# A change to a kernel

A Trainium2 kernel in raw Bass. Each change is traced through the code before it is run; then its result is given, and at the end why.

## The inputs

From the reference program:

~~~python
D_MODEL = 2048
BATCH = 1
SEQ = 256
DEPTH = 1
DEC_BATCH = 8
DEC_SEQ = 4
PAST_LEN = 256
PAGE_SIZE = 128
A_WIDTH = D_MODEL
A_GROUPS = 8
A_GROUP_DIM = A_WIDTH // A_GROUPS
CHUNK = 128
N_HEADS = 16
KV_HEADS = 4
HEAD_DIM = 128
Q_PER_KV = N_HEADS // KV_HEADS
ROPE_DIM = HEAD_DIM // 4
ROPE_THETA = 500000.0
CMP_BLOCK = 32
SLC_BLOCK = 64
CMP_PER_SLC = SLC_BLOCK // CMP_BLOCK
N_SELECT = 8
WINDOW = 512
Q_BLOCK = 128
SCALE = HEAD_DIM ** -0.5
N_GROUPS = 4
EXPERTS_PER_GROUP = 8
N_EXPERTS = N_GROUPS * EXPERTS_PER_GROUP
TOP_K_IN_GROUP = 2
EXPERT_DIM = 256
EPS = 1e-6
NEG = -1e30
FORCE_BONUS = 1e4
Q_COLS = N_HEADS * HEAD_DIM
KV_COLS = KV_HEADS * HEAD_DIM
IN_COLS = 2 * A_WIDTH + Q_COLS + 6 * KV_COLS + 3 * N_HEADS + 2 * D_MODEL
kernel_name = 'hybrid_gmlp_nsa_hmoe_step'
~~~

The reference program's inputs, by name, type and shape:

~~~text
x_prompt: float32 [1, 256, 2048]
x_sample: float32 [8, 4, 2048]
cache_k_cmp: float32 [1, 20, 128, 4, 128]
cache_v_cmp: float32 [1, 20, 128, 4, 128]
cache_k_slc: float32 [1, 20, 128, 4, 128]
cache_v_slc: float32 [1, 20, 128, 4, 128]
state_k_win: float32 [1, 8, 256, 4, 128]
state_v_win: float32 [1, 8, 256, 4, 128]
page_table: int32 [8, 2]
g_mix: float32 [1, 2048]
w_in: float32 [1, 2048, 13360]
a_ln_g: float32 [1, 2048]
a_ln_b: float32 [1, 2048]
a_w_s: float32 [1, 8, 128, 128]
a_b_s: float32 [1, 8, 128]
cmp_pe_k: float32 [1, 32, 128]
cmp_w1_k: float32 [1, 32, 128, 128]
cmp_w2_k: float32 [1, 128, 128]
cmp_pe_v: float32 [1, 32, 128]
cmp_w1_v: float32 [1, 32, 128, 128]
cmp_w2_v: float32 [1, 128, 128]
w_pa: float32 [1, 2048, 2048]
w_pb: float32 [1, 2048, 2048]
w_o: float32 [1, 2048, 2048]
g_ffn: float32 [1, 2048]
w_rg: float32 [1, 2048, 4]
b_rg: float32 [1, 4]
w_re: float32 [1, 2048, 32]
b_re: float32 [1, 32]
w_gate: float32 [1, 32, 2048, 256]
w_up: float32 [1, 32, 2048, 256]
w_down: float32 [1, 32, 256, 2048]
g_final: float32 [2048]
~~~

## The kernel

This version passes the check below. Parts that the changes do not touch are left out, as marked.

~~~python
from contextlib import ExitStack
import numpy as np
import concourse.bass as bass
from concourse import mybir
F32 = mybir.dt.float32
F32R = mybir.dt.float32r
I32 = mybir.dt.int32
U32 = mybir.dt.uint32
ALU = mybir.AluOpType
ACT = mybir.ActivationFunctionType
AX_X = mybir.AxisListType.X
ds = bass.ds
P = 128
D = 2048
KT = D // P
SEQ, DB, DT = 256, 8, 4
NS = DB * DT
TOK = SEQ + NS
ROWS = (P, P, NS)
NH, KVH, GQ, HD = 16, 4, 4, 128
RD, HALF = 32, 16
PAST = 256
PAGES = DB * PAST // P
CB = 32
NSEQ = DB + 1
NCB = PAST // CB
SCALE = float(HD) ** -0.5
EPS = 1e-6
NEG = -1e30
AG = 8
NG, EPG = 4, 8
NE = NG * EPG
ED = 256
CAP = 64
MAXCH = -(-TOK // CAP)
NOVF = 2 * TOK // CAP
NITEM = NE + NOVF
NOWHERE = 1 << 20
# ... lines 39 to 50 left out
def constants():
    f = np.float32
    c = np.zeros((P, CW), f)
    def put(name, a):
        o, w = CONSTS[name]
        a = np.asarray(a, f).reshape(a.shape[0], -1)
        c[:a.shape[0], o:o + w] = a
    r = np.arange(P)
    put("ident", np.eye(P))
    put("before", (r[:, None] < r[None, :]))
    put("ones", np.ones((P, P)))
    put("pmask", np.concatenate([np.zeros((P, P)), np.where(r[None, :] <= r[:, None], 0, NEG)], 1))
    ends = (np.arange(NCB) + 1) * CB - 1
    put("cmask", np.stack([np.where(ends[None] <= (r + q * P)[:, None], 0, NEG) for q in range(2)], 1))
    av = np.ones((P, 3))
    av[:CB - 1, 0] = 0
    put("anyvalid", av)
    row_t = np.arange(NH * DT) % DT
    k = np.arange(NS)
    put("smask", np.where((k // DT)[None, None] == np.arange(DB)[None, :, None],
                          np.where((k % DT)[None, None] <= row_t[:, None, None], 0, NEG), NEG))
# ... lines 72 to 84 left out
    put("iota32", np.tile(np.arange(NE), (P, 1)))
    put("base32", np.tile(np.arange(NE) * CAP, (P, 1)))
    put("iota8", np.tile(np.arange(8), (P, 1)))
    put("ovf_no", np.tile(np.repeat(np.arange(NOVF), NE), (P, 1)))
# ... lines 89 to 92 left out
def bcast(ap, shape):
    return ap.broadcast_to(shape)
class Chain:
    def __init__(self, eng, sem):
        self.eng, self.sem, self.n, self.lead = eng, sem, 0, None
    def value(self):
        return self.n if self.lead is None else self.lead + self.n
    def link(self, ins):
        ins.then_inc(self.sem, 1)
        self.n += 1
        self.eng.wait_ge(self.sem, self.value())
def apart(eng, sem, value, passed):
    if not (isinstance(value, int) and value <= 0):
        eng.wait_ge(sem, value)
        eng.sem_inc(passed, 1)
def loop(eng, chain, count, body, last=False):
    start = chain.n if chain else 0
    body(0)
    if chain:
        per = chain.n - start
        chain.n = start
    with eng.Fori(1, count - last) as i:
        if chain and per:
            chain.lead = i * per
        body(i)
    if chain:
        assert chain.n == start + per
        chain.lead = None
        chain.n = start + per * (count - last)
    if last:
        body(count - 1)
def after(eng, sem, value):
    if not (isinstance(value, int) and value <= 0):
        eng.wait_ge(sem, value)
# ... lines 127 to 129 left out
def build(nc, a, outs, cap_debug=None):
    (y_prompt, y_sample, o_kcp, o_vcp, o_ksp, o_vsp, o_kwp, o_vwp,
     o_kcs, o_vcs, o_kss, o_vss, o_kws, o_vws, o_vchunk) = outs
    with ExitStack() as ctx:
        def sb(name, shape, dt=F32):
            return ctx.enter_context(nc.sbuf_tensor(name, shape, dt))
# ... lines 136 to 139 left out
        slot_d = nc.dram_tensor("slot_d", (NITEM * CAP, 2), I32, kind="Internal").ap()
# ... lines 141 to 151 left out
        qT = mem[:, Q0:Q0 + KT * TOK].rearrange("p (k t) -> p k t", k=KT)
        v_tok = mem[:, U0:U0 + 3 * D].rearrange("p (t c) -> p t c", t=3)
        uT = mem[:, U0 + 3 * D:K0].rearrange("p (k t) -> p k t", k=KT)
        kv = mem[:, K0:W0].rearrange("p (t c) -> p t c", t=3)
# ... lines 156 to 159 left out
        vx = mem[:, U0 + 4096:U0 + 8192].rearrange("p (b t c) -> p b t c", b=2, t=4)
# ... lines 161 to 189 left out
        kT = sb("kT", [P, 2, KVH, TOK])
        hidcT = sb("hidcT", [P, 2, NSEQ * KVH * NCB])
        kcT = sb("kcT", [P, NSEQ * KVH * NCB])
# ... lines 193 to 196 left out
        gbr = sb("gbr", [P, 3, NH, 3])
        gsm = sb("gsm", [NH * DT, DB, 3])
        att = xt[:].rearrange("p t d -> p (t d)")
        page_rows = att[:, 0:1024].rearrange("p (b c) -> p b c", b=2)
        rtmp = att[:, 1024:1024 + 48 * HALF].rearrange("p (k c) -> p k c", k=4)
# ... lines 202 to 210 stand in the diff
        hidc_st = att[:, 5472:5472 + KVH * NCB]
# ... lines 212 to 218 stand in the diff
        hid = kT[:].rearrange("p b h t -> p (b h t)")[0:CAP, KT * CAP + ED:KT * CAP + 2 * ED]
        hidT = sb("hidT", [P, 2, 2 * CAP + P - CAP], F32R)
        sig = kT[:].rearrange("p b h t -> p (b h t)")[:, 0:4 * TOK].rearrange("p (a c t) -> p a c t", a=2, c=2)
        wbr = att[:, 4096:4096 + KT * 48].rearrange("p (k c) -> p k c", k=KT)
        wr = sb("wr", [P, KT, NG + NE])
        rb = sb("rb", [P, NG + NE])
        lg = sb("lg", [P, 3, NG + NE])
        g8 = sb("g8", [P, 3, 8])
        mx8 = sb("mx8", [P, 3, 8])
# ... lines 228 to 242 stand in the diff
        ovf_cmp = kT[:].rearrange("p b h t -> p (b h t)")[:, 0:NOVF * NE].rearrange("p (o e) -> p o e", o=NOVF)
# ... lines 244 to 250 stand in the diff
            o, w = CONSTS[name]
# ... lines 252 to 257 stand in the diff
                  "stores_a stores_g stores_s "
                  "w_in0 w_in1 w_in2 w_in3 w_used "
                  "act_chain dve_chain pe_passed dve_passed pool_passed sp_passed "
                  "squares rstd_sq normed tp_full tp_free "
# ... lines 262 to 268 stand in the diff
                  "ids_ready slots_rdy xg_in xt_done xgh_done xgT_ready hg_done hid_done ht_done hidTh_done hidT_ready "
                  "y_act y_dve y_out piece_in0 piece_in1 piece_in2 piece_in3 piece_in4 piece_in5 hi_done lo_done piece_used "
                  "idx_ready out_idx_ready g_ffn_in o_idx o_xg o_w o_xt o_xgh o_xgT o_hg o_hid o_ht o_hidTh o_hidT o_hi o_lo o_used o_ya o_free o_yout "
                  "x2_done fin_sq fin_ready init_done dve_init kxT_full").split():
# ... lines 273 to 291 left out
        def _(sp):
            def load_x():
                for t in range(2):
                    sp.dma_start(xt[:, t, :], a["x_prompt"][0, t * P:(t + 1) * P, :]).then_inc(s.x_in, 16)
                sp.dma_start(xt[0:NS, 2, :], a["x_sample"].rearrange("b t d -> (b t) d")).then_inc(s.x_in, 16)
            load_x()
            def load(it, u, src, col):
# ... lines 299 to 301 left out
                sp.dma_start(ring[:, u], src[:, 8 * h:8 * h + 8, ds(col, 256)]).then_inc(w_sems[u], 16)
            def stream(first, count, src, col0):
                def body(it):
                    for u in range(4):
                        load(it, u, src, (it - first) * 512 + (col0 + 256 * (u // 2)))
# ... lines 307 to 328 left out
            def load_piece(e, q, done):
                if q < 4:
                    st = staging[q].rearrange("p (k c) -> p k c", k=4)
# ... lines 332 to 341 left out
            def experts(j):
                for b in range(2):
                    e = j * 2 + b
                    for q in range(6):
                        last = isinstance(e, int) and e == NE - 1
# ... lines 347 to 369 left out
            for t in range(3):
                sp.wait_ge(s.fin_ready, t + 1)
                dst = y_prompt[0, t * P:(t + 1) * P, :] if t < 2 else y_sample.rearrange("b t d -> (b t) d")
                sp.dma_start(dst, fin[t][0:ROWS[t]]).then_inc(s.stores_s, 16)
            sp.wait_ge(s.stores_s, 48)
            sp.wait_ge(s.stores_a, 16 * N_STORES_A)
# ... lines 376 to 385 stand in the diff
            pool.wait_ge(s.normed, 3)
            for n, cache in enumerate(("cache_k_cmp", "cache_v_cmp")):
                rows = a[cache].rearrange("l n t h d -> t (l n) (h d)")
# ... lines 389 to 401 left out
            def sequences(i):
                for b in range(2):
                    apart(pool, s.kxT_full, i * 8 + 4 * (b - 1), s.pool_passed)
                    apart(pool, s.tpv_done, i * 2 + (b - 1), s.pool_passed)
                    for u in range(2):
                        page = pool.value_load(ptab[0:1, ds(i * 4 + (2 * b + u), 1)], min_val=0, max_val=a["cache_k_slc"].shape[1] - 1)
                        pool.dma_start(kx[:, b, u], ks[:, ds(page, 1)].rearrange("p a c -> p (a c)")).then_inc(kvx_sems[b], 16)
                        pool.dma_start(vx[:, b, u], vs[:, ds(page, 1)].rearrange("p a c -> p (a c)")).then_inc(kvx_sems[b], 16)
                    pool.dma_start(kx[:, b, 2:4], kw[:, ds(i * 2 + b, 1)].rearrange("p a u c -> p (a u) c")).then_inc(kvx_sems[b], 16)
                    pool.dma_start(vx[:, b, 2:4], vw[:, ds(i * 2 + b, 1)].rearrange("p a u c -> p (a u) c")).then_inc(kvx_sems[b], 16)
            loop(pool, None, DB // 2, sequences)
            pool.wait_ge(s.tpv_done, DB)
# ... lines 414 to 417 left out
            for b in range(DB):
                r = slice(DT * b, DT * b + DT)
                pool.dma_start(wss_raw[r, :, r], a["a_w_s"][0, :, 0:DT, 0:DT].rearrange("g i j -> i g j")).then_inc(s.ws_in, 16)
            for t in range(2):
                pool.dma_start(sbias[:, :, t * P:(t + 1) * P], a["a_b_s"][0].partition_broadcast(P)).then_inc(s.ln_in, 16)
            for b in range(DB):
                pool.dma_start(sbias[:, :, SEQ + DT * b:SEQ + DT * b + DT], a["a_b_s"][0, :, 0:DT].partition_broadcast(P)).then_inc(s.ln_in, 16)
            pool.dma_start(ln_g, a["a_ln_g"][0].partition_broadcast(P)).then_inc(s.ln_in, 16)
            pool.dma_start(ln_b, a["a_ln_b"][0].partition_broadcast(P)).then_inc(s.ln_in, 16)
            pool.wait_ge(s.ws_in, 16 * (1 + DB))
            nc.gpsimd.affine_select(out=ws_raw, in_=ws_raw, compare_op=ALU.is_ge, fill=0.0, base=0,
                                    pattern=[[0, AG], [-1, P]], channel_multiplier=1).then_inc(s.ws_masked, 1)
            nc.gpsimd.affine_select(out=wss_raw, in_=wss_raw, compare_op=ALU.is_ge, fill=0.0, base=0,
                                    pattern=[[0, AG], [-1, NS]], channel_multiplier=1).then_inc(s.ws_masked, 1)
# ... lines 432 to 486 left out
        def _(act):
            ch = Chain(act, s.act_chain)
            A = nc.scalar.activation
# ... lines 490 to 500 left out
            def sum_squares(which, t, wait_sem, value):
# ... lines 502 to 504 left out
                A(squares_at[which][0:ROWS[t]], xt[0:ROWS[t], t, :], ACT.Square, accum_out=ss[0:ROWS[t], t:t + 1]).then_inc(s.squares, 1)
# ... lines 506 to 510 left out
            A(rstd[:], ss[:], ACT.Sqrt, bias=epsb[:, 0:1], scale=1.0 / D).then_inc(s.rstd_sq, 1)
            act.wait_ge(s.normed, 3)
            act.dma_start(wbr, w_view[:, :, C_BR:C_BR + 48]).then_inc(s.wbr_in, 16)
            def kv_even(i):
                act.wait_ge(s.w_used, chunk_done(i, 0))
                nc.scalar.copy(kv[:, 0:2, ds(i * 512, 256)], ps[:, 0:2, 0:256])
                nc.scalar.copy(kv[0:NS, 2, ds(i * 512, 256)], ps[0:NS, 2, 0:256]).then_inc(s.kv_ev_act, 1)
# ... lines 518 to 520 left out
            for t in range(3):
                r = ROWS[t]
                for c, src in enumerate((1, 2, 0)):
                    A(gbr[0:r, t, :, c], ps[0:r, 6, t * 48:(t + 1) * 48].rearrange("p (h c) -> p h c", c=3)[:, :, src], ACT.Sigmoid).then_inc(s.br_done, 1)
            act.wait_ge(s.roped, 1)
            for br, (op, os) in enumerate(((o_kcp, o_kcs), (o_vcp, o_vcs), (o_ksp, o_kss), (o_vsp, o_vss), (o_kwp, None), (o_vwp, None))):
                act.dma_start(op[0, 0].rearrange("(t p) h d -> p t (h d)", p=P), kv[:, 0:2, br * KVC:(br + 1) * KVC]).then_inc(s.stores_a, 16)
                if os is not None:
                    act.dma_start(os[0].rearrange("b t h d -> (b t) (h d)"), kv[0:NS, 2, br * KVC:(br + 1) * KVC]).then_inc(s.stores_a, 16)
                else:
                    dst = (o_kws, o_vws)[br - 4]
                    for b in range(DB):
                        act.dma_start(dst[0, b, PAST - DT:PAST].rearrange("t h d -> t (h d)"),
                                      kv[b * DT:(b + 1) * DT, 2, br * KVC:(br + 1) * KVC]).then_inc(s.stores_a, 16)
            act.wait_ge(s.gates_done, 1)
            act.dma_start(gate_d, gbr[0:NS, 2].rearrange("p h c -> p (h c)")).then_inc(s.gate_out, 16)
            act.wait_ge(s.gate_out, 16)
            for h in range(NH):
                act.dma_start(gsm[h * DT:(h + 1) * DT], gate_d.rearrange("(b t) (h c) -> t b h c", t=DT, c=3)[:, :, h, :]).then_inc(s.gate_in, 16)
            for n in range(2):
# ... lines 541 to 543 left out
                src = ps[:, n, 0:288].rearrange("p (s g h k) -> p s g h k", s=NSEQ, g=2, h=KVH)
                dst = hidcT[:, n].rearrange("p (s h g k) -> p s g h k", s=NSEQ, g=2, h=KVH)
                A(dst[:, :, 0], src[:, :, 0], ACT.Gelu_apprx_tanh)
                A(dst[:, :, 1], src[:, :, 1], ACT.Gelu_apprx_tanh).then_inc(s.cmp_hid, 1)
            def q_even(i):
# ... lines 549 to 574 stand in the diff
                    for h in (0, 2):
                        act.wait_ge(s.kxT_full, n * 4 + (h + 1))
# ... lines 577 to 587 stand in the diff
                    act.wait_ge(s.w_used, chunk_done(i + IT_V, b))
                    A(v_tok[:, 0:2, ds(i * 512 + b * 256, 256)], ps[:, 3 * b:3 * b + 2, 0:256], ACT.Gelu_apprx_tanh)
                    A(v_tok[0:NS, 2, ds(i * 512 + b * 256, 256)], ps[0:NS, 3 * b + 2, 0:256], ACT.Gelu_apprx_tanh).then_inc(s.v_ev, 1)
            loop(act, None, V_IT, v_act)
            act.wait_ge(s.rstd_sq, 2)
            A(rstd[:], mv[:, :, 1], ACT.Sqrt, bias=epsb[:, 0:1]).then_inc(s.rstd_sq, 1)
            act.wait_ge(s.v_ready, 1)
            act.dma_start(o_vchunk[0].rearrange("b t c -> (b t) c"), v_tok[0:NS, 2, :]).then_inc(s.stores_a, 16)
            def u_act(i):
                for b in range(2):
                    act.wait_ge(s.w_used, chunk_done(i + IT_U, b))
                    A(uT[:, ds(i * 4 + 2 * b, 2), :], ps[:, 3 * b:3 * b + 2, 0:TOK], ACT.Gelu_apprx_tanh).then_inc(s.u_ev, 1)
            loop(act, None, U_IT, u_act)
            def m_act(c):
                for half in range(2):
# ... lines 603 to 605 left out
                    A(sig[:, half], ps[:, 0:2, 0:TOK], ACT.Sigmoid).then_inc(s.m_ev_act, 1)
# ... lines 607 to 610 left out
            A(rstd[:], ss[:], ACT.Sqrt, bias=epsb[:, 0:1], scale=1.0 / D).then_inc(s.rstd_sq, 1)
# ... lines 612 to 615 left out
            for t in range(3):
                A(g8[:, t, 0:NG], lg[:, t, 0:NG], ACT.Exp, bias=rs[:, 0, t:t + 1], accum_out=rs[:, 1, t:t + 1]).then_inc(s.lg_done, 1)
            act.wait_ge(s.zsq, 2)
            A(rs[:, 3], rs[:, 2], ACT.Exp).then_inc(s.lg_done, 1)
            def round_weights(slot, q, arrived, n, done):
                act.wait_ge(arrived, n)
                nc.scalar.copy(split[slot][:, 0], staging[q]).then_inc(done, 1)
# ... lines 623 to 630 left out
            def rows_hi(b, full, n, done):
                act.wait_ge(full, n)
                nc.scalar.copy(xgT[b][:, 0, 0:KT * CAP].rearrange("p (n c) -> p n c", n=2), ps[:, 0:2, 0:8 * CAP]).then_inc(done, 1)
# ... lines 634 to 651 left out
            def item(j):
                for b in range(2):
                    e = j * 2 + b
                    first = isinstance(e, int) and e == 0
# ... lines 656 to 691 left out
        def _(dve):
            ch = Chain(dve, s.dve_chain)
# ... lines 694 to 703 left out
            def evac(out, in_, gain=None):
                dve.wait_ge(s.tp_full, tp[0] + 1)
                bank = 6 + tp[0] % 2
                src = in_(ps[:, bank])
# ... lines 708 to 762 left out
            dve.sem_inc(s.gates_done, 1)
# ... lines 764 to 768 left out
            dve.sem_inc(s.kT_ready, 1)
            for n in range(2):
# ... lines 771 to 773 left out
                def pages(i, n=n, pe_b=pe_b):
                    for b in range(2):
                        dve.wait_ge(s.page_T, n * PAGES + (i * 2 + (b + 1)))
                        V.tensor_tensor(rowsT[:, ds(i * 1024 + b * 512, 512)].rearrange("p (a j) -> p a j", j=CB),
                                        ps[:, 6 + b].rearrange("p (a j) -> p a j", j=CB), pe_b, ALU.add).then_inc(s.page_ev, 1)
                loop(dve, ch, PAGES // 2, pages)
                for t in range(2):
                    dve.wait_ge(s.tp_full, tp[0] + 1)
                    V.tensor_tensor(rowsT[:, (16 + t) * 512:(17 + t) * 512].rearrange("p (a j) -> p a j", j=CB),
                                    ps[:, 6 + tp[0] % 2].rearrange("p (a j) -> p a j", j=CB), pe_b, ALU.add).then_inc(s.tp_free, 1)
                    tp[0] += 1
                if n == 0:
                    dve.wait_ge(s.kc_full, 1)
                    V.tensor_copy(kcT[:], ps[:, 2, 0:288]).then_inc(s.kc_ready, 1)
                else:
                    dve.wait_ge(s.vc_full, 1)
                    V.tensor_copy(vc_st, ps[0:NCB, 3]).then_inc(s.vc_ready, 1)
            def q_odd(i):
                dve.wait_ge(s.w_used, chunk_done(i + IT_Q, 1))
                V.tensor_copy(qT[:, ds(i * 4 + 2, 2), :], ps[:, 3:5, 0:TOK]).then_inc(s.q_ev_dve, 1)
# ... lines 794 to 798 left out
            def rope_q(i):
                dve.wait_ge(s.rot_full, i + 1)
                q4 = qT[0:RD, ds(i * 4, 4), :]
                part = scr2[0:RD].rearrange("p (h t) -> p h t", h=4)
                V.tensor_tensor(q4, q4, cosb, ALU.mult)
                link(V.tensor_tensor(part, ps[0:RD, 0:4, 0:TOK], sinb, ALU.mult))
                dve.sem_inc(s.rot_done, 1)
                link(V.tensor_tensor(q4, q4, part, ALU.add))
            loop(dve, ch, 4, rope_q)
# ... lines 808 to 875 stand in the diff
            def sample(i):
                for b in range(2):
                    n = i * 2 + b
                    st = stt[0:64, 0]
# ... lines 880 to 882 left out
                    link(V.tensor_copy(hidc_st, hidcT[:, 1, ds(n * (KVH * NCB), KVH * NCB)]))
                    dve.sem_inc(s.qp_ready, 1)
                    for h in (1, 3):
# ... lines 886 to 910 stand in the diff
            for half in range(2):
                evac(wsT[:, 4 * half:4 * half + 4, :], lambda p: p.rearrange("p (g i) -> p g i", g=4))
            evac(wssT, lambda p: p[0:NS, 0:256].rearrange("p (g i) -> p g i", g=AG))
# ... lines 914 to 921 left out
            dve.sem_inc(s.rstd_sq, 1)
            dve.wait_ge(s.rstd_sq, 3)
            link(V.reciprocal(rstd[:], rstd[:]))
            dve.wait_ge(s.ln_in, 16 * (4 + DB))
# ... lines 926 to 931 left out
            dve.sem_inc(s.v_ready, 1)
            dve.wait_ge(s.u_ev, 2 * U_IT)
            for k in range(KT):
# ... lines 935 to 937 left out
                V.tensor_tensor(uT[:, k, :], uT[:, k, :], t_, ALU.mult).then_inc(s.sp_done, 1)
            def merge(c):
                for half in range(2):
# ... lines 941 to 944 left out
                    if half == 0:
                        link(V.tensor_tensor(m2, ps[:, 3:5, 0:TOK], sig[:, 0], ALU.mult))
                        dve.sem_inc(s.m_ev_dve, 1)
                    else:
                        link(V.tensor_tensor(sig[:, 1], ps[:, 3:5, 0:TOK], sig[:, 1], ALU.mult))
                        link(V.tensor_tensor(m2, m2, sig[:, 1], ALU.add))
                        dve.sem_inc(s.m_ev_dve, 1)
# ... lines 952 to 1112 left out
        def _(pe):
            M = nc.tensor.matmul
            T = nc.tensor.transpose
# ... lines 1116 to 1185 left out
            for n in range(2):
# ... lines 1187 to 1207 left out
                if n == 0:
                    M(ps[:, 2, 0:288], w2[:, 0], hidcT[:, 0], start=True, stop=True).then_inc(s.kc_full, 1)
# ... lines 1210 to 1216 left out
            def q_(i):
# ... lines 1218 to 1223 left out
            def rot(i):
                after(pe, s.rot_done, i)
                for h in range(4):
                    ins = M(ps[0:RD, h, 0:TOK], c_("swap"), qT[:, ds(i * 4 + h, 1), :].rearrange("p a t -> p (a t)"), start=True, stop=True)
# ... lines 1228 to 1271 stand in the diff
                    pe.wait_ge(kvx_sems[b], i * 96 + 96)
                    for h in range(KVH):
                        if h < 2:
                            after(pe, (s.kx_ev_a, s.kx_ev_d)[h], n * 2)
# ... lines 1276 to 1289 left out
                            ins = M(ps[0:64, w, 256:288], qpad[:, h * 64:(h + 1) * 64], kT[:, w, h, SEQ:TOK], start=(h == 0), stop=(h == KVH - 1))
                    for h in range(KVH):
                        ins = M(ps[0:64, 0, 288:296], qpad[:, h * 64:(h + 1) * 64], kcT[:, ds(n * (KVH * NCB) + h * NCB, NCB)], start=(h == 0), stop=(h == KVH - 1))
                    ins.then_inc(s.t_full, 1)
# ... lines 1294 to 1302 stand in the diff
                    for h in range(KVH):
                        out = ps[:, 4, h * 16:(h + 1) * 16]
# ... lines 1305 to 1314 stand in the diff
            def v_(i):
                for b in range(2):
                    if not (isinstance(i, int)):
# ... lines 1318 to 1334 left out
            for k in range(KT):
# ... lines 1336 to 1339 left out
                M(ps[:, k % 2, SEQ:TOK], v_tok[0:NS, 2, k * P:(k + 1) * P], wssT[:, g, :], start=True, stop=True).then_inc(s.sp_full, 1)
# ... lines 1341 to 1411 left out
            def item(j):
                for b in range(2):
                    e = j * 2 + b
                    last = isinstance(e, int) and e == NE - 1
# ... lines 1416 to 1466 left out
~~~

## The check

Each version is built for the chip and then run in the instruction-level simulator with its race detector on. The run must end, and the outputs must be finite and agree with the reference within bounds. A version can fail by a data race, a semaphore race, a deadlock, NaN or inf, wrong values, a read of memory that it has not written, or a refusal by the build. The simulator fills memory that was never written with NaN and refuses most reads of bytes that still belong to an earlier tile. The race detector takes semaphore waits and drains, with what follows from them, as order. Queue order serves between TensorE's matmuls and transposes, except in the row-tile case below; on another engine it does not order a compute instruction's write after an earlier compute instruction's read, whatever the distance. It also counts as data races, when nothing orders them, two engines on one PSUM bank and 32-partition quadrant, reads included; two matmuls from different row tiles of one tiling mode into one bank and quadrant; and two Pool instructions in which different Q7 cores both read or both write the same 16 partitions, the cores being counted from each operand's start partition. A wait on an engine's compute instruction covers its earlier compute instructions. Most reads of SBUF or PSUM bytes last written under another tensor's name are refused, padding included.

## Change 1, to the kernel above

~~~diff
--- before.py
+++ after.py
@@ -202,9 +202,13 @@
         q_st = att[:, 0:1024].rearrange("p (g t) -> p g t", g=GQ)
         v_st = att[:, 1024:1536].rearrange("p (t r d) -> p t r d", t=2, r=2)
         vc_st = att[0:NCB, 1536:2048]
-        pr = att[:, 2048:2048 + 2 * 584].rearrange("p (b c) -> p b c", b=2)
-        pT = att[:, 3216:3216 + 1024].rearrange("p (b c) -> p b c", b=2)
-        pcT = att[:, 4240:4240 + 384].rearrange("p (b c) -> p b c", b=2)
+        PR = 6 * P + 2 * NCB
+        pr = att[:, 2048:2048 + 2 * PR].rearrange("p (b c) -> p b c", b=2)
+        pT = att[:, 3616:3616 + 6 * P]
+        pcT = att[0:NCB, 4384:4384 + 2 * P]
+        tpr = att[0:NH * DT, 2048:2048 + 584]
+        tpT = att[:, 3616:3616 + 256]
+        tpcT = att[0:NS, 4384:4384 + 192]
         qpad = att[:, 4640:4640 + 320]
         vcs_st = att[0:NCB, 4960:5472]
         vch_st = att[0:NCB, 5504:5504 + HD]
@@ -212,7 +216,7 @@
         scr2 = att[:, D:D + 1152]
         squares_at = [mem[:, K0:K0 + D], mem[:, W0 + 3 * D:W0 + 4 * D], mem[:, 10 * D:11 * D]]
         hn_at = [[mem[:, o + D * t:o + D * (t + 1)] for t in range(3)] for o in (U0, W0)]
-        stt = sb("stt", [P, 2, 12])
+        stt = sb("stt", [P, 2, 24])
         bn = sb("bn", [P, 3, 4, 6])
         mv = sb("mv", [P, 3, 2])
         hgate = kT[:].rearrange("p b h t -> p (b h t)")[0:CAP, KT * CAP:KT * CAP + ED]
@@ -228,15 +232,15 @@
         mi8 = sb("mi8", [P, 3, 8], U32)
         mif = sb("mif", [P, 3, 8])
         goh = sb("goh", [P, 3, 8])
-        le4 = sb("le4", [P, 3, EPG, NG])
+        le4 = kT[:].rearrange("p b h t -> p (b h t)")[:, 1152:1248].rearrange("p (t i g) -> p t i g", t=3, i=EPG)
         le = sb("le", [P, 3, 8])
         rs = sb("rs", [P, 12, 3])
-        oh = sb("oh", [P, 3, 2, NE])
+        oh = kT[:].rearrange("p b h t -> p (b h t)")[:, 1248:1440].rearrange("p (t k e) -> p t k e", t=3, k=2)
         selm = sb("selm", [P, 3, NE])
         cnt = sb("cnt", [P, NE])
-        novf = sb("novf", [P, 3, NE])
+        novf = kT[:].rearrange("p b h t -> p (b h t)")[:, 1536:1632].rearrange("p (t e) -> p t e", t=3)
         posn = sb("posn", [P, 3, NE])
-        posn2 = sb("posn2", [P, 3, NE])
+        posn2 = kT[:].rearrange("p b h t -> p (b h t)")[:, 1440:1536].rearrange("p (t e) -> p t e", t=3)
         slotf = sb("slotf", [P, 3, 2])
         sloti = sb("sloti", [P, 3, 2], I32)
         ids = sb("ids", [P, 3, 2, 2], I32)
@@ -244,7 +248,6 @@
         ovf_ef = sb("ovf_ef", [P, NOVF + 1])
         ovf_e = sb("ovf_e", [P, NOVF + 1], I32)
         slots = sb("slots", [CAP, NITEM, 2], I32)
-        slot_fill = sb("slot_fill", [CAP, NITEM * 2], I32)
         idx_in = sb("idx_in", [CAP, 1], I32)
         idx_out = sb("idx_out", [CAP, 1], I32)
         def c_(name, rows=P):
@@ -252,6 +255,15 @@
             return cst[0:rows, o:o + w]
         ident = c_("ident")
         ps = ctx.enter_context(nc.psum_tensor("ps", [P, 8, 512], F32))
+        def score_parts(b):
+            for c, (w, at, wide) in enumerate(((0, 0, P), (1, 0, P), (0, 1, 2 * P), (1, 1, 2 * P), (0, 0, NCB), (1, 0, NCB))):
+                src = (2 * P if c >= 4 else 0) + w * wide
+                dst = (0, 2 * P, 6 * P)[c // 2] + w * wide
+                yield ps[:, 2 * b + at, src:src + wide], pr[:, b, dst:dst + wide], c
+        def kv_heads(eng, chain, heads):
+            def body(kh):
+                heads(kh, isinstance(kh, int) and kh == KVH - 1)
+            loop(eng, chain, KVH, body, last=True)
         S = {}
         for n in ("x_in consts_in small_in_in w_aux_in w1k_in w1v_in wbr_in br_in rows_out ln_in ws_in wss_in ptab_in "
                   "page_in0 page_in1 kv0_in kv1_in gate_out gate_in h2_out slot_fill_out slot_out slots_in yp_in "
@@ -262,7 +274,7 @@
                   "kv_ev_act kv_ev_dve br_full br_done gates_done roped kT_ready "
                   "page_T page_ev cmp_hid_full cmp_hid kc_full kc_ready vc_full vc_ready "
                   "q_ev_act q_ev_dve rot_full rot_done q_ready "
-                  "st_ready s_full s_free sc_ready p_exp p_ready pt_full pt_act pt_dve pv_done o_ev "
+                  "q_staged v_staged s_full sc_ready p_exp p_ready pt_full pt_act pt_dve pv_done o_ev "
                   "kx_ev_a kx_ev_d qp_ready t_full t_free tsc_ready tp_exp tp_ready tpt_full tpt_act tpt_dve tpv_done to_ev "
                   "pool_init v_ev v_ready u_ev sp_full sp_done "
                   "ws_masked m_ev_act m_ev_dve wo_ev zsq lg_full lg_done rank_full rank_done "
@@ -376,10 +388,10 @@
             sp.wait_ge(s.stores_g, 32)
         @block.gpsimd
         def _(pool):
-            nc.gpsimd.memset(slot_fill[:], NOWHERE).then_inc(s.init_done, 1)
+            nc.gpsimd.memset(slots[:], NOWHERE).then_inc(s.init_done, 1)
             pool.dma_start(ptab[:], a["page_table"].rearrange("b n -> (b n)").rearrange("(o n) -> o n", o=1)).then_inc(s.ptab_in, 16)
             pool.wait_ge(s.init_done, 1)
-            pool.dma_start(slot_d.rearrange("(c i) k -> c (i k)", c=CAP), slot_fill[:]).then_inc(s.slot_fill_out, 16)
+            pool.dma_start(slot_d.rearrange("(c i) k -> c i k", c=CAP), slots[:]).then_inc(s.slot_fill_out, 16)
             for src, dst in ((a["state_k_win"], o_kws), (a["state_v_win"], o_vws)):
                 pool.dma_start(dst[0, :, 0:PAST - DT], src[0, :, DT:PAST]).then_inc(s.stores_g, 16)
             pool.wait_ge(s.ptab_in, 16)
@@ -549,26 +561,23 @@
                 act.wait_ge(s.w_used, chunk_done(i + IT_Q, 0))
                 nc.scalar.copy(qT[:, ds(i * 4, 2), :], ps[:, 0:2, 0:TOK]).then_inc(s.q_ev_act, 1)
             loop(act, None, Q_IT, q_even)
-            def heads(kh):
+            def exps(n, b):
+                act.wait_ge(s.sc_ready, n + 1)
+                after(act, s.pt_full, n - 1)
+                for in_, out, c in score_parts(b):
+                    ins = A(out, in_, ACT.Exp, scale=SCALE, bias=stt[:, b, 6 + c:7 + c], accum_out=stt[:, b, 12 + c:13 + c])
+                ins.then_inc(s.p_exp, 1)
+            def heads(kh, last):
                 for g in range(GQ):
-                    for qt in range(2):
-                        n = kh * 8 + (g * 2 + qt)
-                        nk = P * (qt + 1)
-                        b = qt
-                        act.wait_ge(s.sc_ready, n + 1)
-                        st = stt[:, b]
-                        for c, part in enumerate((pr[:, b, 0:nk], pr[:, b, 256:256 + nk], pr[:, b, 512:520])):
-                            ins = A(part, part, ACT.Exp, bias=st[:, 3 + c:4 + c], accum_out=st[:, 6 + c:7 + c])
-                        ins.then_inc(s.p_exp, 1)
-                        act.wait_ge(s.pt_full, n + 1)
-                        after(act, s.pv_done, n - 1)
-                        if qt == 0:
-                            for w in range(2):
-                                ins = nc.scalar.copy(pT[:, b, w * 256:w * 256 + P], ps[:, 4, w * 256:w * 256 + P])
-                        else:
-                            ins = nc.scalar.copy(pT[:, b], ps[:, 4])
-                        ins.then_inc(s.pt_act, 1)
-            loop(act, None, KVH, heads)
+                    n = kh * GQ + g
+                    if not (last and g == GQ - 1):
+                        exps(n + 1, (g + 1) % 2)
+                    act.wait_ge(s.pt_full, n + 1)
+                    after(act, s.pv_done, n)
+                    nc.scalar.copy(pT[:, 0:4 * P], ps[:, 4])
+                    nc.scalar.copy(pT[:, 4 * P:6 * P], ps[:, 5, 0:2 * P]).then_inc(s.pt_act, 1)
+            exps(0, 0)
+            kv_heads(act, None, heads)
             def sample(i):
                 for b in range(2):
                     n = i * 2 + b
@@ -577,11 +586,11 @@
                         nc.scalar.copy(kxT[:, h], ps[:, 6]).then_inc(s.kx_ev_a, 1)
                     act.wait_ge(s.tsc_ready, n + 1)
                     st = stt[0:64, 0]
-                    for c, part in enumerate((pr[0:64, 0, 0:288], pr[0:64, 0, 288:576], pr[0:64, 0, 576:584])):
+                    for c, part in enumerate((tpr[:, 0:288], tpr[:, 288:576], tpr[:, 576:584])):
                         ins = A(part, part, ACT.Exp, bias=st[:, 3 + c:4 + c], accum_out=st[:, 6 + c:7 + c])
                     ins.then_inc(s.tp_exp, 1)
                     act.wait_ge(s.tpt_full, n + 1)
-                    nc.scalar.copy(pT[:, 0, 0:256], ps[:, 2, 0:256]).then_inc(s.tpt_act, 1)
+                    nc.scalar.copy(tpT[:, 0:256], ps[:, 2, 0:256]).then_inc(s.tpt_act, 1)
             loop(act, None, DB // 2, sample)
             def v_act(i):
                 for b in range(2):
@@ -808,68 +817,57 @@
             dve.sem_inc(s.q_ready, 1)
             dve.wait_ge(s.vc_ready, 1)
             dve.wait_ge(s.kc_ready, 1)
-            def heads(kh):
-                apart(dve, s.pv_done, kh * 8, s.dve_passed)
-                V.tensor_copy(q_st, qT[:, ds(kh * 4, 4), 0:SEQ])
+            def maxima(n, b):
+                dve.wait_ge(s.s_full, n + 1)
+                st = stt[:, b]
+                lo, hi = ps[:, 2 * b], ps[:, 2 * b + 1]
+                V.tensor_reduce(st[:, 2:4], hi.rearrange("p (w k) -> p w k", w=2), AX_X, ALU.max)
+                V.tensor_reduce(st[:, 0:2], lo[:, 0:2 * P].rearrange("p (w k) -> p w k", w=2), AX_X, ALU.max)
+                link(V.tensor_reduce(st[:, 4:6], lo[:, 2 * P:2 * P + 2 * NCB].rearrange("p (q k) -> p q k", q=2), AX_X, ALU.max))
+                V.tensor_scalar(st[:, 6:12], st[:, 0:6], -SCALE, None, ALU.mult).then_inc(s.sc_ready, 1)
+            def weigh(n, b):
+                dve.wait_ge(s.p_exp, n + 1)
+                st = stt[:, b]
+                link(V.reciprocal(st[:, 18:24], st[:, 12:18]))
+                gate = gbr[:, 0:2, ds(n, 1), :].rearrange("p q a c -> p q (a c)")
+                V.tensor_tensor(st[:, 0:4].rearrange("p (q w) -> p q w", q=2), st[:, 18:22].rearrange("p (q w) -> p q w", q=2), gate[:, :, 0:2], ALU.mult)
+                link(V.tensor_tensor(st[:, 4:6].unsqueeze(2), st[:, 22:24].unsqueeze(2), gate[:, :, 2:3], ALU.mult))
+                for c, m, k in ((0, 2, P), (2, 2, 2 * P), (4, 2, NCB)):
+                    part = pr[:, b, (0, 2 * P, 6 * P)[c // 2]:][:, 0:m * k].rearrange("p (w k) -> p w k", w=m)
+                    ins = V.tensor_tensor(part, part, bcast(st[:, c:c + 2].unsqueeze(2), [P, m, k]), ALU.mult)
+                ins.then_inc(s.p_ready, 1)
+            def leave(n, b):
+                apart(dve, s.pv_done, n + 1, s.dve_passed)
+                V.tensor_copy(qT[:, ds(n, 1), 0:SEQ].rearrange("p a t -> p (a t)"), ps[:, 6 + b, 0:SEQ]).then_inc(s.o_ev, 1)
+            def stage_q(kh):
+                V.tensor_copy(q_st, qT[:, ds(kh * GQ, GQ), 0:SEQ]).then_inc(s.q_staged, 1)
+            def stage_v(kh):
                 V.tensor_copy(vch_st, vc_st[:, ds(kh * HD, HD)])
                 for c, br in enumerate((3, 5)):
                     ins = V.tensor_copy(v_st[:, :, c], kv[:, 0:2, ds(kh * HD + br * KVC, HD)])
-                link(ins)
-                dve.sem_inc(s.st_ready, 1)
-                def scores(u):
-                    g, qt = u // 2, u % 2
-                    n = kh * 8 + u
-                    nk = P * (qt + 1)
-                    b = qt
-                    st = stt[:, b]
-                    dve.wait_ge(s.s_full, n + 1)
-                    after(dve, s.pt_full, n - 1)
-                    S2 = ps[:, 2 * b:2 * b + 2]
-                    sc = pr[:, b, 0:512].rearrange("p (w k) -> p w k", w=2)
-                    V.scalar_tensor_tensor(out=sc[:, :, 0:nk], in0=S2[:, :, 0:nk], scalar=SCALE,
-                                           in1=bcast(c_("pmask")[:, 2 * P - nk:2 * P].unsqueeze(1), [P, 2, nk]),
-                                           op0=ALU.mult, op1=ALU.add)
-                    link(V.scalar_tensor_tensor(out=pr[:, b, 512:520], in0=S2[:, 0, 256:264], scalar=SCALE,
-                                                in1=c_("cmask")[:, qt * NCB:(qt + 1) * NCB], op0=ALU.mult, op1=ALU.add))
-                    dve.sem_inc(s.s_free, 1)
-                    V.tensor_reduce(st[:, 0:2], sc[:, :, 0:nk], AX_X, ALU.max)
-                    link(V.tensor_reduce(st[:, 2:3], pr[:, b, 512:520], AX_X, ALU.max))
-                    V.tensor_scalar(st[:, 3:6], st[:, 0:3], -1.0, None, ALU.mult).then_inc(s.sc_ready, 1)
-                def weigh(u):
-                    g, qt = u // 2, u % 2
-                    n = kh * 8 + u
-                    nk = P * (qt + 1)
-                    b = qt
-                    st = stt[:, b]
-                    dve.wait_ge(s.p_exp, n + 1)
-                    link(V.reciprocal(st[:, 9:12], st[:, 6:9]))
-                    link(V.tensor_tensor(st[:, 6:9], st[:, 9:12], gbr[:, qt, ds(kh * 4 + g, 1), :].rearrange("p a c -> p (a c)"), ALU.mult))
-                    V.tensor_scalar(pr[:, b, 0:nk], pr[:, b, 0:nk], st[:, 6:7], None, ALU.mult)
-                    V.tensor_scalar(pr[:, b, 256:256 + nk], pr[:, b, 256:256 + nk], st[:, 7:8], None, ALU.mult)
-                    V.tensor_scalar(pr[:, b, 512:520], pr[:, b, 512:520], st[:, 8:9], None, ALU.mult).then_inc(s.p_ready, 1)
-                def leave(u):
-                    g, qt = u // 2, u % 2
-                    n = kh * 8 + u
-                    b = qt
-                    apart(dve, s.pv_done, n + 1, s.dve_passed)
-                    V.tensor_copy(qT[:, ds(kh * 4 + g, 1), qt * P:(qt + 1) * P].rearrange("p a t -> p (a t)"), ps[:, 6 + b, 0:P]).then_inc(s.o_ev, 1)
-                def cmp_out(u):
-                    n = kh * 8 + u
-                    b = u % 2
+                ins.then_inc(s.v_staged, 1)
+            def heads(kh, last):
+                for g in range(GQ):
+                    n = kh * GQ + g
+                    b = g % 2
+                    weigh(n, b)
+                    if not (last and g == GQ - 1):
+                        maxima(n + 1, 1 - b)
+                    if g == GQ - 2 and not last:
+                        stage_q(kh + 1)
+                    if not (isinstance(n, int) and n == 0):
+                        leave(n - 1, 1 - b)
+                        if g == 0:
+                            stage_v(kh)
                     dve.wait_ge(s.pt_full, n + 1)
-                    after(dve, s.pv_done, n - 1)
-                    V.tensor_copy(pcT[0:NCB, b, 0:P], ps[0:NCB, 5, 0:P]).then_inc(s.pt_dve, 1)
-                scores(0)
-                for u in range(8):
-                    if u < 7:
-                        scores(u + 1)
-                    weigh(u)
-                    if u:
-                        leave(u - 1)
-                    cmp_out(u)
-                leave(7)
-            loop(dve, ch, KVH, heads)
-            dve.wait_ge(s.o_ev, 8 * KVH)
+                    after(dve, s.pv_done, n)
+                    V.tensor_copy(pcT, ps[0:NCB, 5, 2 * P:4 * P]).then_inc(s.pt_dve, 1)
+            stage_q(0)
+            maxima(0, 0)
+            stage_v(0)
+            kv_heads(dve, ch, heads)
+            leave(NH - 1, 1)
+            dve.wait_ge(s.o_ev, NH)
             dve.wait_ge(s.gate_in, 16 * NH)
             link(V.memset(qpad, 0.0))
             qpv = qpad.rearrange("p (h r) -> p h r", h=KVH)[:, :, 0:16].rearrange("p h (g t) -> p h g t", g=GQ)
@@ -886,25 +884,25 @@
                         dve.wait_ge(s.kxT_full, n * 4 + (h + 1))
                         V.tensor_copy(kxT[:, h], ps[:, 7]).then_inc(s.kx_ev_d, 1)
                     dve.wait_ge(s.t_full, n + 1)
-                    sc = pr[0:64, 0, 0:576].rearrange("p (w k) -> p w k", w=2)
+                    sc = tpr[:, 0:576].rearrange("p (w k) -> p w k", w=2)
                     V.tensor_scalar(sc[:, :, 0:256], ps[0:64, 0:2, 0:256], SCALE, None, ALU.mult)
                     V.scalar_tensor_tensor(out=sc[:, :, 256:288], in0=ps[0:64, 0:2, 256:288], scalar=SCALE,
                                            in1=bcast(c_("smask", 64)[:, ds(n * NS, NS)].unsqueeze(1), [64, 2, NS]),
                                            op0=ALU.mult, op1=ALU.add)
-                    link(V.tensor_scalar(pr[0:64, 0, 576:584], ps[0:64, 0, 288:296], SCALE, None, ALU.mult))
+                    link(V.tensor_scalar(tpr[:, 576:584], ps[0:64, 0, 288:296], SCALE, None, ALU.mult))
                     V.tensor_reduce(st[:, 0:2], sc, AX_X, ALU.max)
-                    link(V.tensor_reduce(st[:, 2:3], pr[0:64, 0, 576:584], AX_X, ALU.max))
+                    link(V.tensor_reduce(st[:, 2:3], tpr[:, 576:584], AX_X, ALU.max))
                     V.tensor_scalar(st[:, 3:6], st[:, 0:3], -1.0, None, ALU.mult).then_inc(s.tsc_ready, 1)
                     dve.wait_ge(s.tp_exp, n + 1)
                     link(V.reciprocal(st[:, 9:12], st[:, 6:9]))
                     link(V.tensor_tensor(st[:, 6:9], st[:, 9:12], gsm[:, ds(n, 1), :].rearrange("p a c -> p (a c)"), ALU.mult))
                     for c, (lo, hi) in enumerate(((0, 288), (288, 576), (576, 584))):
-                        ins = V.tensor_scalar(pr[0:64, 0, lo:hi], pr[0:64, 0, lo:hi], st[:, 6 + c:7 + c], None, ALU.mult)
+                        ins = V.tensor_scalar(tpr[:, lo:hi], tpr[:, lo:hi], st[:, 6 + c:7 + c], None, ALU.mult)
                     ins.then_inc(s.tp_ready, 1)
                     dve.wait_ge(s.tpt_full, n + 1)
                     V.tensor_copy(vcs_st, ps[0:NCB, 5])
-                    V.tensor_copy(pcT[0:NS, 0, 0:P], ps[0:NS, 3, 0:P])
-                    V.tensor_copy(pcT[0:NCB, 0, P:P + 64], ps[0:NCB, 3, P:P + 64]).then_inc(s.tpt_dve, 1)
+                    V.tensor_copy(tpcT[0:NS, 0:P], ps[0:NS, 3, 0:P])
+                    V.tensor_copy(tpcT[0:NCB, P:P + 64], ps[0:NCB, 3, P:P + 64]).then_inc(s.tpt_dve, 1)
                     apart(dve, s.tpv_done, n + 1, s.dve_passed)
                     V.tensor_copy(qT[:, :, ds(n * DT + SEQ, DT)], ps[:, 4, 0:64].rearrange("p (h t) -> p h t", t=DT)).then_inc(s.to_ev, 1)
             loop(dve, ch, DB // 2, sample)
@@ -1228,44 +1226,62 @@
                 ins.then_inc(s.rot_full, 1)
             loop(pe, None, 4, rot)
             pe.wait_ge(s.q_ready, 1)
-            def heads(kh):
-                pe.wait_ge(s.st_ready, kh + 1)
-                def scores(u):
-                    g, qt = u // 2, u % 2
-                    n = kh * 8 + u
-                    nk = P * (qt + 1)
-                    after(pe, s.s_free, n - 1)
+            def scores(n, kh, g):
+                b = g % 2
+                if g == 0:
+                    pe.wait_ge(s.q_staged, kh + 1)
+                after(pe, s.p_exp, n - 1)
+                for qt, (in_tile, tri) in enumerate(((P, 0), (2 * P, P))):
                     q_ = q_st[:, g, qt * P:(qt + 1) * P]
                     for w in range(2):
-                        M(ps[:, 2 * qt + w, 0:nk], q_, kT[:, w, ds(kh, 1), 0:nk].rearrange("p a t -> p (a t)"), start=True, stop=True)
-                    M(ps[:, 2 * qt, 256:264], q_, kcT[:, ds(kh * NCB + DB * KVH * NCB, NCB)], start=True, stop=True).then_inc(s.s_full, 1)
-                def values(u):
-                    g, qt = u // 2, u % 2
-                    n = kh * 8 + u
-                    b = qt
-                    pe.wait_ge(s.p_ready, n + 1)
-                    after(pe, s.pt_act, n)
-                    after(pe, s.pt_dve, n)
-                    for w in range(2):
-                        for k in range(qt + 1):
-                            T(ps[:, 4, w * 256 + k * P:w * 256 + (k + 1) * P], pr[:, b, w * 256 + k * P:w * 256 + (k + 1) * P], ident)
-                    T(ps[0:NCB, 5, 0:P], pr[:, b, 512:520], ident).then_inc(s.pt_full, 1)
-                    pe.wait_ge(s.pt_act, n + 1)
-                    pe.wait_ge(s.pt_dve, n + 1)
-                    after(pe, s.o_ev, n - 1)
-                    first = True
-                    for w in range(2):
-                        for k in range(qt + 1):
-                            M(ps[:, 6 + b, 0:P], v_st[:, k, w, :], pT[:, b, w * 256 + k * P:w * 256 + (k + 1) * P], start=first, stop=False)
-                            first = False
-                    M(ps[:, 6 + b, 0:P], vch_st, pcT[0:NCB, b, 0:P], start=False, stop=True).then_inc(s.pv_done, 1)
-                scores(0)
-                for u in range(8):
-                    if u < 7:
-                        scores(u + 1)
-                    values(u)
-            loop(pe, None, KVH, heads)
-            pe.wait_ge(s.o_ev, 8 * KVH)
+                        out = ps[:, 2 * b + qt, w * in_tile:(w + 1) * in_tile]
+                        M(out, q_, kT[:, w, ds(kh, 1), 0:in_tile].rearrange("p a t -> p (a t)"), start=True, stop=False)
+                        M(out[:, tri:tri + P], ident, c_("pmask")[:, P:2 * P], start=False, stop=True)
+                    out = ps[:, 2 * b, 2 * P + qt * NCB:2 * P + (qt + 1) * NCB]
+                    M(out, q_, kcT[:, ds(kh * NCB + DB * KVH * NCB, NCB)], start=True, stop=False)
+                    ins = M(out, ident, c_("cmask")[:, qt * NCB:(qt + 1) * NCB], start=False, stop=True)
+                ins.then_inc(s.s_full, 1)
+            def values(n, b):
+                pe.wait_ge(s.pt_act, n + 1)
+                pe.wait_ge(s.pt_dve, n + 1)
+                after(pe, s.o_ev, n - 1)
+                out = ps[:, 6 + b, 0:2 * P]
+                for w in range(2):
+                    M(out, v_st[:, 0, w, :], pT[:, w * 2 * P:(w + 1) * 2 * P], start=(w == 0), stop=False)
+                M(out, vch_st, pcT, start=False, stop=False)
+                for w in range(2):
+                    ins = M(out[:, P:2 * P], v_st[:, 1, w, :], pT[:, (4 + w) * P:(5 + w) * P], start=False, stop=(w == 1))
+                ins.then_inc(s.pv_done, 1)
+            def transposes(n, b):
+                pe.wait_ge(s.p_ready, n + 1)
+                after(pe, s.pt_act, n)
+                after(pe, s.pt_dve, n)
+                for w in range(2):
+                    T(ps[:, 4, 2 * w * P:(2 * w + 1) * P], pr[:, b, w * P:(w + 1) * P], ident)
+                    for k in range(2):
+                        c = (2 + 2 * w + k) * P
+                        out = ps[:, 4, (2 * w + 1) * P:(2 * w + 2) * P] if k == 0 else ps[:, 5, w * P:(w + 1) * P]
+                        T(out, pr[:, b, c:c + P], ident)
+                for qt in range(2):
+                    ins = T(ps[0:NCB, 5, (2 + qt) * P:(3 + qt) * P], pr[:, b, 6 * P + qt * NCB:6 * P + (qt + 1) * NCB], ident)
+                ins.then_inc(s.pt_full, 1)
+            def heads(kh, last):
+                for g in range(GQ):
+                    n = kh * GQ + g
+                    b = g % 2
+                    if g < GQ - 1:
+                        scores(n + 1, kh, g + 1)
+                    elif not last:
+                        scores(n + 1, kh + 1, 0)
+                    if not (isinstance(n, int) and n == 0):
+                        if g == 1:
+                            pe.wait_ge(s.v_staged, kh + 1)
+                        values(n - 1, 1 - b)
+                    transposes(n, b)
+            scores(0, 0, 0)
+            kv_heads(pe, None, heads)
+            values(NH - 1, 1)
+            pe.wait_ge(s.o_ev, NH)
             def sample(i):
                 for b in range(2):
                     n = i * 2 + b
@@ -1294,9 +1310,9 @@
                     apart(pe, s.tp_ready, n + 1, s.pe_passed)
                     for w in range(2):
                         for k in range(2):
-                            T(ps[:, 2, (2 * w + k) * 64:(2 * w + k + 1) * 64], pr[0:64, 0, w * 288 + k * P:w * 288 + (k + 1) * P], ident[0:64, 0:64])
-                        T(ps[0:NS, 3, w * 64:(w + 1) * 64], pr[0:64, 0, w * 288 + 256:w * 288 + 288], ident[0:64, 0:64])
-                    T(ps[0:NCB, 3, 128:192], pr[0:64, 0, 576:584], ident[0:64, 0:64]).then_inc(s.tpt_full, 1)
+                            T(ps[:, 2, (2 * w + k) * 64:(2 * w + k + 1) * 64], tpr[:, w * 288 + k * P:w * 288 + (k + 1) * P], ident[0:64, 0:64])
+                        T(ps[0:NS, 3, w * 64:(w + 1) * 64], tpr[:, w * 288 + 256:w * 288 + 288], ident[0:64, 0:64])
+                    T(ps[0:NCB, 3, 128:192], tpr[:, 576:584], ident[0:64, 0:64]).then_inc(s.tpt_full, 1)
                     pe.wait_ge(s.tpt_act, n + 1)
                     pe.wait_ge(s.tpt_dve, n + 1)
                     after(pe, s.to_ev, n)
@@ -1305,10 +1321,10 @@
                         for w in range(2):
                             for k in range(2):
                                 c = (2 * w + k) * 64 + h * 16
-                                M(out, vx[:, b, 2 * w + k, h * HD:(h + 1) * HD], pT[:, 0, c:c + 16], start=(w == 0 and k == 0), stop=False)
+                                M(out, vx[:, b, 2 * w + k, h * HD:(h + 1) * HD], tpT[:, c:c + 16], start=(w == 0 and k == 0), stop=False)
                             c = (3 + 2 * w) * KVC + h * HD
-                            M(out, kv[0:NS, 2, c:c + HD], pcT[0:NS, 0, w * 64 + h * 16:w * 64 + h * 16 + 16], start=False, stop=False)
-                        ins = M(out, vcs_st[:, h * HD:(h + 1) * HD], pcT[0:NCB, 0, 128 + h * 16:128 + h * 16 + 16], start=False, stop=True)
+                            M(out, kv[0:NS, 2, c:c + HD], tpcT[0:NS, w * 64 + h * 16:w * 64 + h * 16 + 16], start=False, stop=False)
+                        ins = M(out, vcs_st[:, h * HD:(h + 1) * HD], tpcT[0:NCB, 128 + h * 16:128 + h * 16 + 16], start=False, stop=True)
                     ins.then_inc(s.tpv_done, 1)
             loop(pe, None, DB // 2, sample)
             pe.wait_ge(s.to_ev, DB)
~~~

### Trace

1. Hunks in order.
- 202: `pr` becomes 2 x 784 columns from 2048, `pT` 768 from 3616, `pcT` 8 rows x 256 from 4384; new sample views `tpr`, `tpT`, `tpcT`.
- 212: `stt` grows to 24 columns per buffer.
- 228, 244: `le4`, `oh`, `posn2`, `novf` become views of `kT` columns 1152 to 1632; `slot_fill` goes.
- 252: helpers `score_parts`, `kv_heads`.
- 262: `st_ready`, `s_free` give way to `q_staged`, `v_staged`.
- 376: `slots` is filled and stored to `slot_d`.
- 549, 577: ACT runs Exp straight from PSUM banks 0 to 3; copies banks 4 and 5 to `pT`; sample views renamed.
- 808, 886: DVE maxima, weights, staging, bank 5 to `pcT`, output from bank 6 + b.
- 1228, 1294, 1305: PE scores with masks added by matmul, transposes, values; sample views renamed.

2. Space in `att` (3 x 2048 = 6144 columns). `PR` = 768 + 16 = 784, so `pr` ends at 2048 + 1568 = 3616, `pT` at 4384, `pcT` at 4640, where `qpad` begins. `tpr` ends at 2632, `tpT` at 3872, `tpcT` at 4576. No overlap within either set. `stt` adds 96 bytes per partition, while five removed tensors free more.

3. Do the `kT` views collide? `sig` ends at 1152 and `ovf_cmp` at 288, so neither overlaps. `hgate` (1024 to 1280) and `hid` (1280 to 1536) do overlap `le4`, `oh`, `posn2`, in rows 0 to 63. The routing and expert lines that write them are left out; expert rows come through the slots that routing produces, but the exact waits are not printed. Left without a finding.

4. Does `slots` keep its fill until the DMA has read it? `memset(slots[:], NOWHERE)` increments `init_done`; Pool waits for 1 before the store. Shapes are [64, 41, 2] on both sides. The later load into `slots` is left out.

5. Score mapping. `score_parts(b)`: c = 0, 1 read bank 2b columns 0 and 128 into `pr` 0 and 128; c = 2, 3 read bank 2b+1 columns 0 and 256 into 256 and 512; c = 4, 5 read bank 2b columns 256 and 264 into 768 and 776. PE writes these places. Maxima land in `st[:, 0:6]` in the same order, biases in 6 to 11. The indices agree.

6. Accumulation bits. `M(out, q_, ..., start=True, stop=False)` followed by `M(out[:, tri:tri + P], ident, ...)`: each pair completes before the next `start=True` in its bank. By the Trainium skill's PSUM page, `first_mm` clears bits and not data, so finished columns stay and the mask adds where the bit is set. For qt = 1, columns 0 to 255 are set and the mask adds at 128 to 255. In `values`, `start=(w == 0)` covers 0 to 255 and the rest add. The sums are sound.

7. Score bank reuse. `after(pe, s.p_exp, n - 1)`: for n = 2 it needs one, namely `exps(0)`. That follows `sc_ready` 1, which follows the DVE reductions. So PE overwrites banks 0 and 1 only after both readers. DVE maxima and ACT exps of one n are in sequence by `sc_ready`; neighbouring n use the other bank pair.

8. Waits for n = 0, 1. PE: scores(0), scores(1), then `p_ready` 1. DVE: maxima(0), stage_v, weigh(0) on `p_exp` 1, maxima(1) on `s_full` 2, then `pt_full` 1. ACT: exps(0), exps(1) on `sc_ready` 2, `pt_full` 1. PE then runs scores(2), waits `v_staged` 1, `pt_act` 1, `pt_dve` 1. All are met. Middle, n = 4: values(3) still uses the old `v_st`; leave(3) waits `pv_done` 4, then stage_v(1) rewrites it, and PE waits `v_staged` 2 before values(4). Last: `last and g == GQ - 1` omits score 16 on all three engines; values(15) and leave(15) follow. No cycle.

9. `q_st` rewrite: stage_q(kh + 1) comes after maxima of 4kh + 3, whose `s_full` covers all score matmuls of that kh. `pr` rewrite: exps(n + 1) waits `pt_full` n, so transposes(n - 1) are through. Ordered.

10. Banks 4 and 5. `transposes` places qt1 w0 k1 and w1 k1 through `ps[:, 5, w * P:(w + 1) * P]`, columns 0 to 255 of bank 5 on all 128 partitions, and the compressed parts at `ps[0:NCB, 5, (2 + qt) * P:...]`, columns 256 to 511, rows 0 to 7. The final transpose increments `pt_full`.
Who evacuates? ACT: `nc.scalar.copy(pT[:, 4 * P:6 * P], ps[:, 5, 0:2 * P])`. DVE: `V.tensor_copy(pcT, ps[0:NCB, 5, 2 * P:4 * P])`. Is anything between them?

11. ACT's waits before its copy, n = 0: `sc_ready` 2, `pt_full` 1, `pv_done` 0 (skipped). DVE's: `p_exp` 1, `s_full` 2, `pt_full` 1, none on `pt_act`. ACT has none on `pt_dve`; those two are waited on only by PE. The read of bank 4 before ACT's bank 5 copy delays it but is no order. For n = 6 the waits are `pt_full` 7 and `pv_done` 6 on both sides, with DVE also waiting `pv_done` 6 in leave(5): again nothing. At n = 15 likewise.
The two accesses meet in bank 5, partitions 0 to 7 and so quadrant 0. Disjoint columns do not help: the Trainium skill's PSUM page says collisions go by bank and quadrant, reads against reads included. The check counts it as a data race. The removed code had ACT on bank 4 alone and DVE on bank 5 alone.

12. A second suspicion: rows 0 to 30 of the first tile have every compressed key masked, so x = -1e30. DVE rounds x * -SCALE for the bias, while `A(out, in_, ACT.Exp, scale=SCALE, bias=...)` is, by the ScalarE page, one fused multiply-add with a single rounding. An inexact product leaves a residue near 1e21, whose Exp is inf or 0. Before, the score was scaled first and the bias cancelled exactly. Whether the simulator fuses is not shown; a separately rounded product would give exactly 0. Possible, not certain.

13. Banks 6 and 7: values(n) waits `o_ev` n - 1, leave reads after `pv_done`. Sample code merely renames views: bank 2 to ACT, banks 3 and 5 to DVE, which stay apart.

14. Weighing. The unordered ACT and DVE reads of bank 5, quadrant 0, stand on every schedule and in all 16 heads. The fused residue in Exp is a lesser possibility of non-finite values, dependent on arithmetic not printed. The forecast is a data race on PSUM bank 5.

Verdict before the run: it fails with a data race (chance of passing: 4 in 100).

### Result

The version produced NaN or inf.

~~~text
NonfiniteError: stt has 31 nonfinite elements, 12.109375%
~~~

## Trying a fix

Step 12: the 31 elements are rows 0 to 30; 12.109375% means 256 elements, fitting `stt` operand `st[:, 22:24]`. A finite `cmask` penalty small enough for rounding cures it. Step 11's still-present bank 5 race needs DVE to wait on `pt_act`.

~~~diff
--- before.py
+++ after.py
@@ -62,5 +62,5 @@
     put("pmask", np.concatenate([np.zeros((P, P)), np.where(r[None, :] <= r[:, None], 0, NEG)], 1))
     ends = (np.arange(NCB) + 1) * CB - 1
-    put("cmask", np.stack([np.where(ends[None] <= (r + q * P)[:, None], 0, NEG) for q in range(2)], 1))
+    put("cmask", np.stack([np.where(ends[None] <= (r + q * P)[:, None], 0, -1048576.0) for q in range(2)], 1))
     av = np.ones((P, 3))
     av[:CB - 1, 0] = 0
@@ -860,5 +860,5 @@
                         if g == 0:
                             stage_v(kh)
-                    dve.wait_ge(s.pt_full, n + 1)
+                    dve.wait_ge(s.pt_act, n + 1)
                     after(dve, s.pv_done, n)
                     V.tensor_copy(pcT, ps[0:NCB, 5, 2 * P:4 * P]).then_inc(s.pt_dve, 1)
~~~

The scaled penalty is about 92682, so bias rounding leaves under 0.01: sums in fully masked rows stay positive and finite, while partly masked keys still vanish. ACT's copy follows `pt_full`, so `pt_act` covers that wait and orders both bank 5 reads. ACT needs only `sc_ready` n + 2, already issued, so no cycle appears. Left-out users of `cmask` and the reused `kT` columns remain risks. Chance of passing: 80 in 100.

The patched version passed the check.

The run passes with both hunks together: the non-finite `stt` is gone, but neither hunk was tested alone, and the patched version was not run on a chip. The patch cures the fault; DVE's `pcT` copy gives up its overlap with ACT's copies. "ACT needs only `sc_ready` n + 2" is false: its copies also wait for `pt_full` n + 1 and `pv_done` n; still no cycle. No bound on scores is printed for the penalty 1048576. Fully masked rows now hold a softmax of their rounded scores instead of eight equal weights; that this leaves the output right rests on how `anyvalid` enters the gates, in lines left out, and on the run that passed.

## Why change 1 failed

The deciding rule is the one that step 12 takes from the ScalarE page: one fused multiply-add with a single rounding. DVE's bias is a product rounded on its own, so for -1e30 the residue can reach about 4.7e21 instead of 0.

A negative residue makes all eight Exp values 0, the sum 0 and `V.reciprocal(st[:, 18:24], st[:, 12:18])` inf; a positive one makes Exp inf at once. A chip would meet the fault too: the page measured the single rounding on trn2, and either sign gives non-finite values.

Before the change, DVE wrote the scaled, masked score and Exp took no scale. The bias was the exact negative of the maximum, so each fully masked row gave Exp of 0, and its sum was 8.

The trace in hindsight. Step 12 reached the right place and then stopped: "Possible, not certain." It left open whether the simulator fuses the addition, though it had just cited the page that says the chip does, and it did not carry the value 0 onward through the sum to the reciprocal.

Step 14 then ranked the faults wrongly. `weigh(0, 0)` runs before `p_ready` 1; `transposes` waits for that, and ACT and DVE read bank 5 only after `pt_full` 1. The non-finite value is therefore met before the first bank 5 read of head 0.

The race of steps 10 and 11 holds by the stated rule, but no run here shows it: the failing run reported the non-finite values, and the patched version already orders the two reads through `pt_act`.

To carry over. When a softmax scale moves from before the mask into the activation's fused scale and bias, work out a fully masked row: a rounded bias need not cancel the unrounded product, and at order 1e29 what is left can be huge, so follow Exp of the residue through the sum and the reciprocal.
